# A change to a kernel

A Trainium2 kernel in Tile. Each change is traced through the code before it is run; then its result is given, and at the end why.

## The inputs

From the reference program:

~~~python
D_MODEL = 1024
BATCH = 1
SEQ = 2048
DEPTH = 2
N_MIXERS = 2
RMS_EPS = 1e-6
LN_EPS = 1e-5
CHUNK = 128
A_WIDTH = 2 * D_MODEL
A_GROUPS = 8
A_GROUP_DIM = A_WIDTH // A_GROUPS
B_WIDTH = 3 * D_MODEL // 2
B_HEADS = 12
B_HEAD_DIM = B_WIDTH // B_HEADS
CONV_WIDTH = 4
RG_C = 8.0
N_A_LAYERS = (DEPTH + 1) // 2
N_B_LAYERS = DEPTH // 2
kernel_name = "hybrid_sgu_rglru_trunk"
_drawn_inputs = setup_inputs
def setup_inputs(seed: int = 0) -> dict:
    key = jax.random.key(seed)
    ks = jax.random.split(key, 20)
    f32 = jnp.float32
    x = jax.random.normal(ks[0], (BATCH, SEQ, D_MODEL), f32)
    norm_w = 1.0 + 0.05 * jax.random.normal(ks[1], (DEPTH, D_MODEL), f32)
    a_w_in = jax.random.normal(ks[2], (N_A_LAYERS, D_MODEL, 3 * A_WIDTH), f32) * D_MODEL ** -0.5
    a_ln_w = 1.0 + 0.05 * jax.random.normal(ks[3], (N_A_LAYERS, A_WIDTH), f32)
    a_ln_b = 0.02 * jax.random.normal(ks[4], (N_A_LAYERS, A_WIDTH), f32)
    a_w_s = jax.random.normal(ks[5], (N_A_LAYERS, A_GROUPS, CHUNK, CHUNK), f32) * CHUNK ** -0.5
    a_b_s = 1.0 + 0.05 * jax.random.normal(ks[6], (N_A_LAYERS, A_GROUPS, CHUNK), f32)
    a_w_out = jax.random.normal(ks[7], (N_A_LAYERS, A_WIDTH, D_MODEL), f32) * A_WIDTH ** -0.5
    b_w_in = jax.random.normal(ks[8], (N_B_LAYERS, D_MODEL, 2 * B_WIDTH), f32) * D_MODEL ** -0.5
    b_conv_w = jax.random.normal(ks[9], (N_B_LAYERS, CONV_WIDTH, B_WIDTH), f32) * CONV_WIDTH ** -0.5
    b_conv_b = 0.02 * jax.random.normal(ks[10], (N_B_LAYERS, B_WIDTH), f32)
    b_gate_a_w = jax.random.normal(ks[11], (N_B_LAYERS, B_HEADS, B_HEAD_DIM, B_HEAD_DIM), f32) * B_HEAD_DIM ** -0.5
    b_gate_a_b = 0.02 * jax.random.normal(ks[12], (N_B_LAYERS, B_WIDTH), f32)
    b_gate_x_w = jax.random.normal(ks[13], (N_B_LAYERS, B_HEADS, B_HEAD_DIM, B_HEAD_DIM), f32) * B_HEAD_DIM ** -0.5
    b_gate_x_b = 0.02 * jax.random.normal(ks[14], (N_B_LAYERS, B_WIDTH), f32)
    a_c = jax.random.uniform(ks[15], (N_B_LAYERS, B_WIDTH), f32, minval=0.9, maxval=0.999)
    a0 = a_c ** (1.0 / RG_C)
    b_lambda = jnp.log(a0) - jnp.log1p(-a0)
    b_w_out = jax.random.normal(ks[16], (N_B_LAYERS, B_WIDTH, D_MODEL), f32) * B_WIDTH ** -0.5
    norm_f_w = 1.0 + 0.05 * jax.random.normal(ks[17], (D_MODEL,), f32)
    return {
        "x": x, "norm_w": norm_w,
        "a_w_in": a_w_in, "a_ln_w": a_ln_w, "a_ln_b": a_ln_b,
        "a_w_s": a_w_s, "a_b_s": a_b_s, "a_w_out": a_w_out,
        "b_w_in": b_w_in, "b_conv_w": b_conv_w, "b_conv_b": b_conv_b,
        "b_gate_a_w": b_gate_a_w, "b_gate_a_b": b_gate_a_b,
        "b_gate_x_w": b_gate_x_w, "b_gate_x_b": b_gate_x_b,
        "b_lambda": b_lambda, "b_w_out": b_w_out,
        "norm_f_w": norm_f_w,
    }
def setup_inputs(seed=0):
    import zlib
    import numpy as np
    out = dict(_drawn_inputs(seed))
    spreads = {}
    factors = {'a_ln_w': 4.599,
     'a_ln_b': 22.41,
     'a_b_s': 2.999,
     'b_gate_a_b': 55.233,
     'b_gate_x_b': 27.137}
    for name, (base, spread) in spreads.items():
        noise = np.random.default_rng([zlib.crc32(name.encode()), seed]).standard_normal(out[name].shape)
        drawn = base * np.exp(spread * noise) if base else spread * noise
        out[name] = __import__('jax').numpy.asarray(drawn.astype(out[name].dtype))
    for name, factor in factors.items():
        out[name] = (out[name] * factor).astype(out[name].dtype)
    return out
~~~

## The kernel

This version passes the check below. Parts that the changes do not touch are left out, as marked.

~~~python
from contextlib import ExitStack
import numpy as np
import concourse.bass as bass
import concourse.tile as tile
from concourse import mybir
from concourse._compat import with_exitstack
F32 = mybir.dt.float32
F32R = mybir.dt.float32r
AF = mybir.ActivationFunctionType
ALU = mybir.AluOpType
P = 128
D = 1024
S = 2048
AW = 2048
BW = 1536
NH = 12
T = 512
TB = 2 * T
NB = S // TB
RMS_EPS = 1e-6
LN_EPS = 1e-5
C_NA, C_NB, C_NF = 0, 8, 16
C_LNW, C_LNB = 24, 40
C_CW, C_CB = 56, 104
C_GA, C_GX, C_LAM = 116, 128, 140
N_PAR = 152
MADE = (1, 5, 6, 2, 7, 3, 4)
USED = (1, 5, 6, 2, 7, 4, 3)
I_UG, I_AO = 0, 16
N_ITEMS = 24
AG = ((0, 0), (1, 0), (0, 1), (1, 1))
KT = (0, 2, 1, 3, 4, 6, 5, 7)
VG = (
    ((0, ((0,),)), (1, ((0,),)), (0, ((1,),)), (1, ((1,),))),
    (),
)
VP = {0: (1, 2, 6, 5, 7, 3, 4), 2: (1, 5, 6, 3, 7, 2, 4)}
I_V = N_ITEMS
@with_exitstack
def trunk(ctx: ExitStack, tc: tile.TileContext, xT, WI, WV, WB, WO, WG, par, wsT, bs, outT):
    nc = tc.nc
    const = ctx.enter_context(tc.tile_pool(name="const", bufs=1))
    tops = ctx.enter_context(tc.tile_pool(name="tops", bufs=14))
    wops = ctx.enter_context(tc.tile_pool(name="wops", bufs=8))
    raws = ctx.enter_context(tc.tile_pool(name="raws", bufs=4))
    smp = ctx.enter_context(tc.tile_pool(name="smp", bufs=2))
    work = ctx.enter_context(tc.tile_pool(name="work", bufs=12))
    pjp = ctx.enter_context(tc.tile_pool(name="pjp", bufs=3, space=bass.MemoryType.PSUM))
    pbp = ctx.enter_context(tc.tile_pool(name="pbp", bufs=2, space=bass.MemoryType.PSUM))
    def pj(name):
        return pjp.tile([P, 2, T], F32, tag="pj", name=name)
    def pb(name):
        return pbp.tile([P, T], F32, tag="pb", name=name)
    def wk(name):
        return work.tile([P, 1028], F32, tag="wk", name=name)[:, :TB].rearrange(
            "p (a t) -> p a t", a=2
        )
    def sm(name, tag="sm"):
        return smp.tile([P, T], F32, tag=tag, name=name)
    def split(dst, src):
        nc.scalar.copy(dst[:, 0], src)
        nc.vector.tensor_tensor(dst[:, 1], src, dst[:, 0].bitcast(F32), ALU.subtract)
    saved = {}
    made = []
    def wop(name):
        return wops.tile([P, 2, T], F32R, tag="wop", name=name)
    def prep_v(i, k, c):
        st = {}
        def load(j):
            def f():
                st[j] = raws.tile([P, 2, T], F32, tag="raw", name=f"rv{i}_{k}_{j}")
                kt = 8 * c + KT[2 * j]
                nc.sync.dma_start(st[j], WV[kt : kt + 3 : 2].rearrange("k p t -> p k t"))
            return f
        def make(n):
            def f():
                t = wop(f"wv{i}_{k}_{n}")
                split(t, st[n // 2][:, n % 2, :])
                return t
            return f
        return [((i, "v", k, KT[n]), make(n), load(n // 2) if n % 2 == 0 else None)
                for n in range(8)]
    def prep_vs(i):
        st = {}
        def src(h, j, u):
            return 8 * (2 + h) + 2 * u + j
        def two(p, h, j, u):
            def f():
                st[p, u] = raws.tile([P, 2, T], F32, tag="raw", name=f"rs{i}_{p}{u}")
                k = src(h, j, u)
                nc.sync.dma_start(st[p, u], WV[k : k + 3 : 2].rearrange("k p t -> p k t"))
            return f
        def pair(p, *hj, u):
            def f():
                st[p, u] = raws.tile([P, 2, T], F32, tag="raw", name=f"rs{i}_{p}{u}")
                for n, (h, j) in enumerate(hj):
                    nc.sync.dma_start(st[p, u][:, n], WV[src(h, j, u)])
            return f
        def make(p, u):
            def f():
                sub = nc.vector.tensor_tensor
                if p in (5, 7):
                    r = st[p, u]
                else:
                    r = st[p, u - u % 2][:, u % 2]
                if p == 5:
                    if u % 2 == 0:
                        st["s", u] = wk(f"vs{i}_{u}")
                    v = st["s", u - u % 2][:, u % 2]
                    sub(v, r[:, 0], r[:, 1], ALU.add)
                elif p == 6:
                    v = st["s", u - u % 2][:, u % 2]
                    sub(v, v, r, ALU.subtract)
                elif p == 3:
                    v = r
                    sub(v, v, st["s", u - u % 2][:, u % 2], ALU.subtract)
                elif p == 7:
                    v = r[:, 0]
                    sub(v, v, r[:, 1], ALU.subtract)
                else:
                    v = r
                t = wop(f"ws{i}_{p}{u}")
                split(t, v)
                return t
            return f
        units = []
        for p in VP[2]:
            for u in range(4):
# ... lines 129 to 132 left out
                elif u % 2 == 0:
                    get = two(p, *{1: (0, 0), 6: (0, 0), 3: (0, 1), 2: (0, 1), 4: (1, 1)}[p], u)
                else:
                    get = None
                units.append(((i, "vs", 2, p, u), make(p, u), get))
        return units
    def prep_item(i, m, keep=False, use=True, src=lambda m, h: WI[m, h]):
        st = {}
        tag = f"{i}_{m}" if use else f"c{m}"
        def load():
            for h in range(2):
                st[h] = raws.tile([P, 2, T], F32, tag="raw", name=f"raw{tag}_{h}")
                nc.sync.dma_start(st[h], src(m, h))
        def make(p):
            def f():
                lf, rt = st[0], st[1]
                if p == 1:
                    src = lf[:, 0]
                elif p == 5:
                    src = st["s"] = sm(f"s{tag}")
                    nc.vector.tensor_tensor(src, rt[:, 0], rt[:, 1], ALU.add)
                elif p == 6:
                    src = st["s"]
                    nc.vector.tensor_tensor(src, src, lf[:, 0], ALU.subtract)
                elif p == 2:
                    src = lf[:, 1]
                elif p == 7:
                    src = rt[:, 0]
                    nc.vector.tensor_tensor(src, lf[:, 0], src, ALU.subtract)
                elif p == 4:
                    src = rt[:, 1]
                else:
                    src = lf[:, 1]
                    nc.vector.tensor_tensor(src, src, st["s"], ALU.subtract)
                t = wop(f"w{tag}_{p}")
                split(t, src)
                if keep:
                    saved[m, p] = tc.dram_tile([P, 2, T], F32, name=f"keep{m}_{p}")
                    nc.sync.dma_start(saved[m, p], t.bitcast(F32))
                return t
            return f
        return [((i, m, p), make(p), load if p == 1 else None) for p in MADE]
    def load_item(i, m):
        def make(p):
            def f():
                t = wop(f"w{i}_{m}_{p}")
                nc.sync.dma_start(t.bitcast(F32), saved[m, p])
                return t
            return f
        return [((i, m, p), make(p), None) for p in MADE]
    def prep_two(keys, name, src):
        st = {}
        def load():
            st[0] = raws.tile([P, 2, T], F32, tag="raw", name=f"r{name}")
            nc.sync.dma_start(st[0], src)
        def make(k):
            def f():
                t = wop(f"w{name}_{k}")
                split(t, st[0][:, k])
                return t
            return f
        return [(key, make(k), load if k == 0 else None) for k, key in enumerate(keys)]
    def prep_g(i, b):
        st = {}
        def load():
            st[0] = raws.tile([P, 2, T], F32, tag="raw", name=f"rg{i}_{b}")
            nc.sync.dma_start(st[0][:, 0], WG[b])
        def make():
            t = wop(f"wg{i}_{b}")
            split(t, st[0][:, 0])
            return t
        return [((i, "g", b), make, load)]
    def woven(items, more={}):
        out, prev = [], None
        for k, it in enumerate([*items, None]):
            o = {key[2]: (key, f, load) for key, f, load in it} if it else {}
            for p in (1, -4, 5, -3, 6, 2, 7):
                if p > 0 and it:
                    out.append(o[p])
                if p < 0 and prev:
                    out.append(prev[-p])
                out += more.get((k, p), [])
            prev = o
        return out
    ahead = [
        [(None, f, load) for _, f, load in prep_item(0, m, keep=True, use=False)]
        for m in range(I_AO, N_ITEMS)
    ]
    stream = []
    for i in range(NB):
        for k, (c, _) in enumerate(VG[i]):
            units = prep_v(i, k, c)
            stream += units
        if i > 0:
            for p in VP[0]:
                for u in range(4):
                    make = load_item(i, I_V + u)[MADE.index(p)][1]
                    stream.append(((i, "vs", 0, p, u), make, None))
        stream += prep_vs(i)
        more = {}
        if i == 0:
            for k in range(0, 16, 2):
                n = ahead.pop(0)
                more |= {(k, 6): n[:3], (k, 2): n[3:6], (k, 7): n[6:]}
        stream += woven([prep_item(i, m) for m in range(I_UG, I_AO)], more)
        for m in range(I_AO, N_ITEMS):
            stream += load_item(i, m)
        for n in range(NH):
            tile_x, tile_g = (
                prep_two([(i, "b", n, z, u) for u in range(2)], f"b{i}_{n}{z}", WB[n, z])
                for z in range(2)
            )
            if n == 0:
                stream += [tile_x[0], tile_g[0], tile_x[1], tile_g[1]]
                continue
            stream += tile_x
            if i == 0 and n in (1, 3, 5, 7):
                more = [
                    (None, f, load) for _, f, load in prep_item(
                        0, I_V + n // 2, keep=True, use=False,
                        src=lambda m, h: WV[8 * h + 2 * (m - I_V) :][:2].rearrange(
                            "k p t -> p k t"
                        ),
                    )
                ]
                stream += more[:4]
            if n % 2 == 1:
                stream += prep_g(i, n // 2)
            stream += tile_g
            if i == 0 and n in (1, 3, 5, 7):
                stream += more[4:]
        for a, g in AG:
            for r in range(2):
                stream += prep_two(
                    [(i, "o", r, a, g, kk) for kk in range(2)], f"o{i}_{r}{a}{g}", WO[r, g, a]
                )
        for a, g in AG:
            stream += prep_two(
                [(i, "o", 2, a, g, kk) for kk in range(2)], f"o{i}_2{a}{g}", WO[2, g, a]
            )
    assert not ahead
    LOOK, FAR = 4, 8
    ready = {}
    at = {}
    for k, (key, _, _) in enumerate(stream):
        if key is not None:
            at[key] = len(at)
    loads, makes = [0, 0], [0, 0]
    def advance(c, n, f):
        while c[0] < len(stream) and c[1] <= n:
            key, make, load = stream[c[0]]
            f(key, make, load)
            c[0] += 1
            c[1] += key is not None
    def load_one(key, make, load):
        if load is not None:
            load()
    def make_one(key, make, load):
        t = make()
        if key is not None:
            ready[key] = t
    def advance_to(k):
        advance(loads, k, load_one)
    def make_to(k):
        advance(makes, k, make_one)
    def take(key):
        advance_to(at[key] + FAR)
        make_to(at[key] + LOOK)
        return ready.pop(key)
    def mm3(out, sh, sl, mh, ml, first, last):
        for n, (s, m) in enumerate(((sh, mh), (sh, ml), (sl, mh))):
            nc.tensor.matmul(
                out, lhsT=s, rhs=m, start=first and n == 0, stop=last and n == 2,
                skip_group_check=True,
            )
    pp = const.tile([P, N_PAR], F32, name="pp")
    nc.sync.dma_start(pp, par)
    def col(c):
        return pp[:, c : c + 1]
    ones = const.tile([P, P], F32, name="ones")
    eps = const.tile([P, 2], F32, name="eps")
    ident = const.tile([P, P], F32, name="ident")
    halo = const.tile([P, NH, 3], F32, name="halo")
    state = const.tile([P, NH], F32, name="state")
    c8 = const.tile([P, NH], F32, name="c8")
    c8n = const.tile([P, NH], F32, name="c8n")
# ... lines 319 to 358 left out
    def load_sgu(i):
        ts = [wk(f"sgu{i}_{k}") for k in range(3)]
        for d, t in zip(sgu["d"], ts):
            nc.sync.dma_start(t, d)
        sgu[i] = tuple(ts)
# ... lines 364 to 382 left out
    def rsqrt(r, x, m, t, scale, e):
        nc.scalar.activation(m, x, AF.Identity, bias=eps[:, e : e + 1], scale=scale)
        nc.scalar.activation(r, m, AF.Sqrt)
        nc.vector.reciprocal(r, r)
        nc.vector.tensor_tensor(t, r, r, ALU.mult)
        nc.vector.scalar_tensor_tensor(t, t, -0.5, m, ALU.mult, ALU.mult)
        nc.vector.scalar_tensor_tensor(r, t, 1.5, r, ALU.add, ALU.mult)
    class Norm:
        def __init__(self, name):
            self.name, self.acc, self.n = name, None, 0
        def add(self, t, eng=nc.vector):
            for kk in range(2):
                if self.acc is None:
                    self.acc = sm(f"sa_{self.name}", "acc")
                    nc.scalar.activation(self.acc, t[:, kk, :], AF.Square)
                else:
                    q = sm(f"sq_{self.name}_{self.n}")
                    nc.scalar.activation(q, t[:, kk, :], AF.Square)
                    eng.tensor_tensor(self.acc, self.acc, q, ALU.add)
                self.n += 1
        def columns(self):
            st = pb(f"st_{self.name}")
            for n in range(4):
                nc.tensor.matmul(
                    st[:, n : n + 1], lhsT=self.acc[:, n * P : (n + 1) * P], rhs=ones[:, 0:1],
                    start=True, stop=True,
                )
            c = self.c = self.acc[:, 0:12].rearrange("p (k n) -> p k n", k=3)
            rsqrt(c[:, 0], st[:, 0:4], c[:, 1], c[:, 2], 1.0 / D, 0)
            return c[:, 0]
        def row(self, r):
            d = sm(f"nd_{self.name}")
            b = pb(f"bc_{self.name}")
            for n in range(4):
                ns = slice(n * P, (n + 1) * P)
                nc.vector.tensor_scalar(d[:, ns], ident, self.c[:, 0, n : n + 1], None, ALU.mult)
                nc.tensor.matmul(b[:, ns], lhsT=ones, rhs=d[:, ns], start=True, stop=True)
            nc.scalar.copy(r, b)
        def finish(self, r):
            self.columns()
            self.row(r)
    xv = xT.rearrange("(g k a p) t -> g a p k t", g=2, k=2, a=2, p=P)
    ov = outT.rearrange("(g k a p) t -> g a p k t", g=2, k=2, a=2, p=P)
    def span(i, th):
        return slice(i * TB + th * T, i * TB + (th + 1) * T)
    QUADS = [(a, th, g) for g in range(2) for th in range(2) for a in range(2)]
    def load_x(i, th, what):
        out = {}
        for g in range(2):
            for a in range(2):
                t = wk(f"{what}{i}_{a}{th}{g}")
                nc.sync.dma_start(t, xv[g, a][:, :, span(i, th)])
                out[a, th, g] = t
        return out
    def top(name):
        return tops.tile([P, 2, 2, T], F32R, tag="top", name=name)
    def top_of(name, src):
        t = top(name)
        split(t, src)
        return t
    class Sums:
        def __init__(self, name, q, have=None):
            self.name, self.q, self.o = name, q, dict(have or {})
        def make(self, *ps):
            q = self.q
            for p in ps:
                d, x, y = {
                    1: ((0, 0), None, None),
                    5: ((0, 0), (0, 1), (0, 0)),
                    6: ((0, 0), (1, 1), (0, 0)),
                    2: ((1, 0), None, None),
                    7: ((0, 1), (1, 1), (0, 1)),
                    4: ((1, 0), (1, 0), (0, 0)),
                    3: ((1, 1), None, None),
                }[p]
                if x is not None:
                    nc.vector.tensor_tensor(q[d], q[x], q[y], ALU.subtract)
                if p not in self.o:
                    self.o[p] = top_of(f"{self.name}_{p}", q[d])
            return self.o
    class Pair:
        def __init__(self, i, m, tp, outs, c21, finish):
            self.i, self.m, self.tp, self.outs = i, m, tp, outs
            self.c21, self.finish = c21, finish
            self.id = f"{i}_{m}"
        def mm(self, p, out, first):
            w = take((self.i, self.m, p))
            for n in range(4):
                ws = slice(n * P, (n + 1) * P)
                t = self.tp[n // 2][p]
                mm3(
                    out, w[:, 0, ws], w[:, 1, ws], t[:, 0, n % 2, :], t[:, 1, n % 2, :],
                    first and n == 0, n == 3,
                )
        def p1(self):
            self.J = pj(f"J{self.id}")
            self.mm(1, self.J[:, 0], True)
            self.oa, self.ob = self.outs()
            nc.scalar.copy(self.oa[:, 0], self.J[:, 0])
        def p5(self):
            self.mm(5, self.J[:, 1], True)
        def p6(self):
            self.mm(6, self.J[:, 0], False)
            nc.scalar.copy(self.oa[:, 1], self.J[:, 0])
        def p2(self):
            y = pb(f"Y{self.id}")
            self.mm(2, y, True)
            nc.vector.tensor_tensor(self.oa[:, 0], self.oa[:, 0], y, ALU.add)
        def p7(self):
            self.mm(7, self.J[:, 0], False)
            nc.scalar.copy(self.ob[:, 1], self.J[:, 0])
            nc.vector.tensor_tensor(self.ob[:, 1], self.ob[:, 1], self.J[:, 1], ALU.add)
        def p4(self):
            self.mm(4, self.J[:, 0], False)
            self.c21(self.ob[:, 0], self.J[:, 0])
        def p3(self):
            self.mm(3, self.J[:, 1], False)
            nc.vector.tensor_tensor(self.oa[:, 1], self.oa[:, 1], self.J[:, 1], ALU.add)
            self.finish(self.oa, self.ob)
    def run_pairs(pairs, hooks):
        prev = None
        for k, q in enumerate([*pairs, None]):
            steps = []
            if q is not None:
                steps.append(q.p1)
            if prev is not None:
                steps.append(prev.p4)
            if q is not None:
                steps.append(q.p5)
            if prev is not None:
                steps.append(prev.p3)
            if q is not None:
                steps += [q.p6, q.p2, q.p7]
            for n, f in enumerate(steps):
                f()
                for g in hooks.get((k, n), ()):
                    g()
            prev = q
    def out_round(i, m0, tp, x, after=None, orders=(MADE, MADE)):
        for g in range(2):
            acc = {}
            def mm(p, out, first):
                w = take((i, m0 + g, p))
                for n in range(2):
                    for kk in range(2):
                        ws = slice((2 * n + kk) * P, (2 * n + kk + 1) * P)
                        mm3(
                            out[:, n], w[:, 0, ws], w[:, 1, ws], tp[p][:, 0, kk, :],
                            tp[p][:, 1, kk, :], first and kk == 0, kk == 1,
                        )
            for p in orders[g]:
                z = "Z" if p in (5, 3) else "Y" if p == 2 else "X"
                new = z not in acc
                if new:
                    acc[z] = pj(f"{z}{i}_{m0 + g}")
                mm(p, acc[z], new)
                a, th = {1: (0, 0), 5: (1, 1), 6: (0, 1), 2: (0, 0), 7: (1, 1), 3: (0, 1), 4: (1, 0)}[p]
                t = x[a, th, g]
                nc.vector.tensor_tensor(t, t, acc[z], ALU.add)
                for f in (after or {}).get((g, p), ()):
                    f()
    def load_y(name, yd):
        q = {}
        def get():
            for a in range(2):
                t = tops.tile([P, 2, 2, T], F32, tag="top", name=f"{name}_{a}")
                nc.sync.dma_start(t, yd[a].rearrange("h p k t -> p h k t"))
                for th in range(2):
                    q[a, th] = t[:, th]
        return get, Sums(name, q)
    def y_tile(name):
        return tc.dram_tile([2, 2, P, 2, T], F32, name=name)
    def spill_y(yd, j, a, t):
        nc.sync.dma_start(yd[a].rearrange("h p k t -> p h k t")[:, :, j % 2, :], t)
    def a_values(i, bt, tp, step, hv=None, r=None):
        vd = [tc.dram_tile([8, P, T], F32, name=f"vd{i}_{c}") for c in range(4)]
        stats = const.tile([P, 8, 4, 6], F32, tag="bn", name=f"bn{i}")
        def mm(b, kt, w, tt, out):
            n, a = kt // 2, kt % 2
            b = b[a, tt // 4][n // 2]
            ts = slice((tt % 4) * P, (tt % 4 + 1) * P)
            mm3(
                out, b[:, 0, n % 2, ts], b[:, 1, n % 2, ts], w[:, 0], w[:, 1], kt == KT[0],
                kt == KT[-1],
            )
        def evict(c, tt, srcs, rs):
            t = wk(f"v{i}_{c}_{tt}")
            if len(srcs) == 1 and rs is None:
                nc.scalar.activation(t, srcs[0], AF.Gelu_apprx_tanh)
            else:
                for k in range(2):
                    src = srcs[k] if len(srcs) > 1 else srcs[0][:, k]
                    nc.scalar.activation(
                        t[:, k], src, AF.Gelu_apprx_tanh,
                        scale=1.0 if rs is None else rs[:, tt + k : tt + k + 1],
                    )
            for k in range(2):
                nc.vector.bn_stats(stats[:, tt + k, c, :], t[:, k])
            nc.sync.dma_start(vd[c][tt : tt + 2].rearrange("k p t -> p k t"), t)
        for k, (c, turns) in enumerate(VG[i]):
            w, n = {}, 0
            raw = hv is not None and k < 2
            for ths in turns:
                tts = [4 * th + t for th in ths for t in range(4)]
                acc = [pj(f"pv{i}_{k}_{n}{q}") for q in range(min(len(tts) // 2, 3))]
                last = [pb(f"pv{i}_{k}_{n}{q}") for q in range(len(tts) - 2 * len(acc))]
                for kt in KT:
                    if kt not in w:
                        w[kt] = take((i, "v", k, kt))
                    for q, tt in enumerate(tts):
                        out = acc[q // 2][:, q % 2] if q < 2 * len(acc) else last[q - 2 * len(acc)]
                        mm(hv if raw else bt, kt, w[kt], tt, out)
                    step(k, n)
                    n += 1
                rs = r() if raw else None
                for q in range(len(acc)):
                    evict(c, tts[2 * q], [acc[q]], rs)
                if last:
                    evict(c, tts[-2], last, rs)
        def products(c0, p, into=None):
            first = into is None
            if into is None:
                if p != 1:
                    a = pj(f"pz{i}_{c0}{p}")
                    into = [a[:, 0], a[:, 1], *(pb(f"pz{i}_{c0}{p}{q}") for q in range(2))], a
                else:
                    a = [pj(f"px{i}_{c0}{p}{q}") for q in range(2)]
                    into = [a[q // 2][:, q % 2] for q in range(4)], a
# ... lines 611 to 621 left out
        def v_tiles(c, th):
            return [wk(f"v{i}_{c}_{th}{q}") for q in range(2)]
        def pieces(ts, o, x):
            if x:
                return [(ts[q], o[1][q]) for q in range(2)]
            return [(ts[0], o[1]), (ts[1][:, 0], o[0][2]), (ts[1][:, 1], o[0][3])]
        def keep(ts, o, x):
            for t, b in pieces(ts, o, x):
                nc.scalar.copy(t, b)
        def plus(ts, o, x):
            for t, b in pieces(ts, o, x):
                nc.vector.tensor_tensor(t, t, b, ALU.add)
        def done(c, th, ts, src=None):
            for q in range(2):
                t, tt = ts[q], 4 * th + 2 * q
                nc.scalar.activation(t, t if src is None else src[q], AF.Gelu_apprx_tanh)
                for k in range(2):
                    nc.vector.bn_stats(stats[:, tt + k, c, :], t[:, k])
                nc.sync.dma_start(vd[c][tt : tt + 2].rearrange("k p t -> p k t"), t)
        for c0 in (2,) if VG[i] else (0, 2):
            v = {}
            for p in VP[c0]:
                if p == 1:
                    X = products(c0, 1)
                    v[1, 1] = v_tiles(c0, 0)
                    keep(v[1, 1], X, True)
                elif p == 2:
                    Z = products(c0, 2)
                    plus(v[1, 1], Z, False)
                    done(c0, 0, v[1, 1])
                elif p == 5:
                    Z = products(c0, 5)
                    v[2, 2] = v_tiles(c0 + 1, 1)
                    keep(v[2, 2], Z, False)
                    if (1, 2) in v:
                        plus(v[1, 2], Z, False)
                        Z = None
# ... lines 659 to 662 left out
                elif p == 3:
                    Z = products(c0, 3, Z)
                    plus(v[1, 2], Z, False)
                    done(c0, 1, v[1, 2])
                elif p == 7:
                    products(c0, 7, X)
                    plus(v[2, 2], X, True)
                    done(c0 + 1, 1, v[2, 2])
                else:
                    products(c0, 4, X)
                    done(c0 + 1, 0, v_tiles(c0 + 1, 0), X[1])
        mv = const.tile([P, 8, 2], F32, tag="mv", name=f"mv{i}")
        for tt in range(8):
            nc.vector.bn_aggr(mv[:, tt, :], stats[:, tt].rearrange("p a b -> p (a b)"))
        rs = const.tile([P, 4, 8], F32, tag="rstd", name=f"rstd{i}")
        rsqrt(rs[:, 0], mv[:, :, 1], rs[:, 1], rs[:, 2], 1.0, 1)
        nc.vector.scalar_tensor_tensor(
            rs[:, 3], mv[:, :, 0], -1.0, rs[:, 0], ALU.mult, ALU.mult
        )
        return vd, rs
    def a_gates(i, tp, values):
        vd, rs = values
        wc, *b2 = sgu[i]
        wcv = wc.rearrange("p a t -> p (a t)").rearrange("p (g t) -> p g t", t=P)
        yd = [y_tile(f"ya{i}_{r}") for r in range(4)]
        u, v, s = {}, {}, {}
        def load_v(j):
            v[j] = []
            for th in range(2):
                t = wk(f"vl{i}_{j}_{th}")
                tv = t.rearrange("p a t -> p (a t)").rearrange("p (n c) -> p n c", c=256)
                cs = slice((j % 2) * 256, (j % 2 + 1) * 256)
                nc.sync.dma_start(
                    tv, vd[j // 2][4 * th : 4 * th + 4, :, cs].rearrange("n p c -> p n c")
                )
                v[j].append(tv)
        def norm_v(j, th):
            for n in range(4):
                tt, tv = 4 * th + n, v[j][th]
                nc.scalar.activation(
                    tv[:, n], tv[:, n], AF.Identity, bias=rs[:, 3, tt : tt + 1],
                    scale=rs[:, 0, tt : tt + 1],
                )
        def spatial(j, cc):
            t = wk(f"sp{i}_{j}_{cc}")
            bias = b2[j // 4].rearrange("p a (g t) -> p (a g) t", t=P)
            k = (2 * j + cc) % 8
            for th in range(2):
                pS = pb(f"ps{i}_{j}_{cc}{th}")
                for n in range(4):
                    nc.tensor.matmul(
                        pS[:, n * P : (n + 1) * P], lhsT=v[j][th][:, n, cc * P : (cc + 1) * P],
                        rhs=wcv[:, j, :], start=True, stop=True,
                    )
                nc.vector.scalar_tensor_tensor(
                    t[:, th].rearrange("p (n t) -> p n t", t=P),
                    pS.rearrange("p (n t) -> p n t", t=P), col(C_LNW + 2 * j + cc),
                    bias[:, k : k + 1, :].broadcast_to([P, 4, P]), ALU.mult, ALU.add,
                )
            nc.vector.tensor_tensor(u[j][cc], u[j][cc], t, ALU.mult)
        def outs(name):
            return lambda: (wk(f"{name}a"), wk(f"{name}b"))
        def act(f):
            return lambda dst, src: nc.scalar.activation(dst, src, f)
        def end_u(j):
            def f(oa, ob):
                nc.scalar.activation(oa, oa, AF.Gelu_apprx_tanh)
                nc.scalar.activation(ob[:, 1], ob[:, 1], AF.Gelu_apprx_tanh)
                u[j] = (oa, ob)
            return f
        def end_g(j):
            def f(oa, ob):
                nc.scalar.activation(ob[:, 1], ob[:, 1], AF.Silu)
                nc.scalar.activation(oa, oa, AF.Silu)
                for cc, t in ((1, ob), (0, oa)):
                    nc.vector.tensor_tensor(u[j][cc], u[j][cc], t, ALU.mult)
                    spill_y(yd[j // 2], j, cc, u[j][cc])
            return f
        pairs, hooks = [], {}
        load_v(0)
        for j in range(8):
            pairs.append(Pair(
                i, I_UG + 2 * j, tp, outs(f"u{i}_{j}"), act(AF.Gelu_apprx_tanh), end_u(j)
            ))
            pairs.append(Pair(
                i, I_UG + 2 * j + 1, tp, outs(f"g{i}_{j}"), act(AF.Silu), end_g(j)
            ))
            k = 2 * j + 1
            for th in range(2):
                hooks.setdefault((k - 1, 2 + 2 * th), []).append(lambda j=j, th=th: norm_v(j, th))
            hooks[k, 4] = [lambda j=j: spatial(j, 0)]
            hooks[k, 6] = [lambda j=j: spatial(j, 1)]
            if j < 7:
                hooks[k, 6].append(lambda j=j: load_v(j + 1))
        run_pairs(pairs, hooks)
        return yd
    class Head:
        def __init__(self, i, n, gw, yd):
            self.i, self.n, self.id = i, n, f"{i}_{n}"
            self.gw, self.yd = gw, yd
        def flat(self, t):
            return t.rearrange("p a t -> p (a t)")
        def conv(self, px, rb):
            n = self.n
            xb = work.tile([P, 1028], F32, tag="wk", name=f"xb{self.id}")
            nc.vector.tensor_tensor(
                xb[:, 3 : 3 + TB].rearrange("p (a t) -> p a t", a=2), px, rb, ALU.mult
            )
            nc.gpsimd.tensor_copy(xb[:, 0:3], halo[:, n, :])
            nc.gpsimd.tensor_copy(halo[:, n, :], xb[:, TB : TB + 3])
            xc = self.xc = wk(f"xc{self.id}")
            xf = self.flat(xc)
            nc.scalar.activation(
                xf, xb[:, 3 : 3 + TB], AF.Identity, bias=col(C_CB + n), scale=col(C_CW + 4 * n + 3)
            )
            for k in range(3):
                nc.vector.scalar_tensor_tensor(
                    xf, xb[:, k : k + TB], col(C_CW + 4 * n + k), xf, ALU.mult, ALU.add
                )
            self.ch = work.tile([P, 2, T], F32R, tag="wk", name=f"xch{self.id}")
            self.cl = work.tile([P, 2, T], F32R, tag="wk", name=f"xcl{self.id}")
            nc.scalar.copy(self.ch, xc)
            nc.vector.tensor_tensor(self.cl, xc, self.ch.bitcast(F32), ALU.subtract)
        def silu(self, pg, rb):
            self.sg = wk(f"sg{self.id}")
            nc.vector.tensor_tensor(self.sg, pg, rb, ALU.mult)
            nc.scalar.activation(self.sg, self.sg, AF.Silu)
        def gates(self):
            n = self.n
            if n % 2 == 0:
                self.gw[0] = take((self.i, "g", n // 2))
            w = self.gw[0]
            ps = [pj(f"pr{self.id}"), [pb(f"pi{self.id}{th}") for th in range(2)]]
            for g in range(2):
                o = (2 * (n % 2) + g) * P
                for th in range(2):
                    mm3(
                        ps[g][:, th] if g == 0 else ps[g][th], w[:, 0, o : o + P],
                        w[:, 1, o : o + P], self.ch[:, th], self.cl[:, th], True, True,
                    )
            self.r, self.gi = wk(f"r{self.id}"), wk(f"gi{self.id}")
            nc.scalar.activation(self.r, ps[0], AF.Sigmoid, bias=col(C_GA + n))
            for th in range(2):
                nc.scalar.activation(self.gi[:, th], ps[1][th], AF.Sigmoid, bias=col(C_GX + n))
        def decay(self):
            n, r, q = self.n, self.r, self.xc
            nc.vector.tensor_tensor(self.gi, self.gi, self.xc, ALU.mult)
            self.a = wk(f"a{self.id}")
            nc.scalar.activation(self.a, r, AF.Exp, scale=c8[:, n : n + 1])
            nc.scalar.activation(r, r, AF.Tanh, scale=c8n[:, n : n + 1])
            nc.scalar.activation(q, self.a, AF.Square)
            nc.vector.scalar_tensor_tensor(r, q, 1.0, r, ALU.add, ALU.mult)
        def scan(self):
            n, gi = self.n, self.gi
            r, a, q, g = (self.flat(t) for t in (self.r, self.a, self.xc, gi))
            nc.scalar.activation(r, r, AF.Sqrt)
            nc.vector.tensor_tensor(g, g, r, ALU.mult)
            nc.vector.tensor_tensor_scan(q, a, g, state[:, n : n + 1], ALU.mult, ALU.add)
            nc.gpsimd.tensor_copy(state[:, n : n + 1], q[:, TB - 1 : TB])
            nc.vector.tensor_tensor(self.sg, self.xc, self.sg, ALU.mult)
            spill_y(self.yd[n // 4], n // 2, n % 2, self.sg)
    def b_branch(i, hb, rb, hooks):
        yd = [y_tile(f"yb{i}_{r}") for r in range(3)]
        gw = {}
        heads = [Head(i, n, gw, yd) for n in range(NH)]
        def proj(out, n, z, us=(0, 1)):
            for u in us:
                w = take((i, "b", n, z, u))
                for a, th in ((0, 0), (1, 1), (0, 1), (1, 0)):
                    t = hb[a, th, u]
                    for kk in range(2):
                        o = (2 * kk + a) * P
                        mm3(
                            out[:, th], w[:, 0, o : o + P], w[:, 1, o : o + P], t[:, 0, kk],
                            t[:, 1, kk], u == 0 and a == th and kk == 0,
                            u == 1 and a != th and kk == 1,
                        )
        def after(n, k):
            for f in hooks.get((n, k), ()):
                f()
        for n in range(NH):
            px = pj(f"px{i}_{n}")
            if n == 0:
                pg = pj(f"pg{i}_{n}")
                for u in range(2):
                    proj(px, n, 0, (u,))
                    proj(pg, n, 1, (u,))
                    if u == 0:
                        after(0, 0)
            else:
                proj(px, n, 0)
                heads[n - 1].gates()
# ... lines 855 to 864 left out
    def load_yb(i, r, yd):
        out = {}
        for a in range(2):
            t = tops.tile([P, 2, 2, T], F32, tag="top", name=f"yr{i}_{r}{a}")
            nc.sync.dma_start(t, yd[r][a].rearrange("h p k t -> p h k t"))
            for th in range(2):
                out[a, th] = top_of(f"yb{i}_{r}{a}{th}", t[:, th])
        return out
    def b_out(i, rs, y, x, hooks):
        w = {}
        def mm(r, a, g, th, out):
            for kk in range(2):
                if (r, a, g, kk) not in w:
                    w[r, a, g, kk] = take((i, "o", r, a, g, kk))
                t = w[r, a, g, kk]
                for j in range(4):
                    yt = y[r][j % 2, th]
                    o = j * P
                    mm3(
                        out[:, kk], t[:, 0, o : o + P], t[:, 1, o : o + P], yt[:, 0, j // 2],
                        yt[:, 1, j // 2], r == rs[0] and j == 0, r == rs[-1] and j == 3,
                    )
        groups = [[(a, g, th) for th in range(2)] for a, g in AG]
        for k, group in enumerate(groups):
            out = {q: pj(f"po{i}_{rs[0]}{k}{q[2]}") for q in group}
            for r in rs:
                for q in group:
                    mm(r, *q, out[q])
            for a, g, th in group:
                t = x[a, th, g]
                nc.vector.tensor_tensor(t, t, out[a, g, th], ALU.add)
            for f in hooks.get(k, ()):
                f()
    def b_close(i, y, x, nm):
# ... lines 899 to 901 left out
        def products(k, a, g):
            th, o, n = parts[k]
            out = pj(f"pc{i}_{k}{a}{g}")
            for kk in range(2):
                if (a, g, kk) not in w:
                    w[a, g, kk] = take((i, "o", 2, a, g, kk))
                t = w[a, g, kk]
# ... lines 909 to 919 left out
            else:
                m = AG.index((a, g))
                if m == 0:
                    s = sq[k] = smp.tile([P, T], F32, tag="acc", name=f"sac{k}")
                else:
                    s = sq[k, m] = sm(f"sqc{k}{m}")
                nc.scalar.activation(s.rearrange("p (k t) -> p k t", k=2), t, AF.Square)
                if m in (1, 2):
                    nc.vector.tensor_tensor(sq[k], sq[k], s, ALU.add)
        def sums(k):
            st[k] = pb(f"stc{k}")
            for q in range(2):
                for n, (s, kk) in enumerate((s, kk) for s in (sq[k], sq[k, 3]) for kk in range(2)):
                    o = kk * (T // 2) + q * P
                    nc.tensor.matmul(
                        st[k][:, q : q + 1], lhsT=s[:, o : o + P], rhs=ones[:, 0:1],
                        start=n == 0, stop=n == 3,
                    )
        def finish(k):
            th, o, n = parts[k]
            if k == 0:
                rb = sm("rc", "rb")
                nm.finish(rb)
            else:
                c = sm(f"cc{k}", "rb")[:, 0:12].rearrange("p (k n) -> p k n", k=3)
                rsqrt(c[:, 0, :2], st[k][:, 0:2], c[:, 1, :2], c[:, 2, :2], 1.0 / D, 0)
# ... lines 946 to 961 left out
        for k in range(3):
            for m, (a, g) in enumerate(AG):
                products(k, a, g)
                if k > 0 and m == 0:
# ... lines 966 to 970 left out
    def store(i, th, x, rb):
        for g in range(2):
            for a in range(2):
                t = x[a, th, g]
                for kk in range(2):
                    c = C_NF + 4 * g + 2 * kk + a
                    nc.vector.scalar_tensor_tensor(
                        t[:, kk], t[:, kk], col(c), rb, ALU.mult, ALU.mult
                    )
                nc.sync.dma_start(ov[g, a][:, :, span(i, th)], t)
    class Half:
        def __init__(self, i, th):
            self.i, self.th, self.x = i, th, {}
        def load(self, in_tops=False):
            i, th = self.i, self.th
            if not in_tops:
                self.x = load_x(i, th, "xa")
                return
            for g in range(2):
                t = tops.tile([P, 2, 2, T], F32, tag="top", name=f"xt{i}_{g}")
                for a in range(2):
                    nc.sync.dma_start(t[:, a], xv[g, a][:, :, span(i, th)])
                    self.x[a, th, g] = t[:, a]
        def norm(self, eng=nc.vector):
            i, th = self.i, self.th
            nm = Norm(f"a{i}_{th}")
            for g in range(2):
                for a in range(2):
                    nm.add(self.x[a, th, g], eng)
            self.r = sm(f"ra{i}_{th}", "rb")
            nm.finish(self.r)
        def scale(self):
            for g in range(2):
                for a in range(2):
                    t = self.x[a, self.th, g]
                    for kk in range(2):
                        c = C_NA + 4 * g + 2 * kk + a
                        nc.vector.scalar_tensor_tensor(
                            t[:, kk], t[:, kk], col(c), self.r, ALU.mult, ALU.mult
                        )
        def split(self, bt):
            for g in range(2):
                for a in range(2):
                    bt.setdefault((a, self.th), []).append(
                        top_of(f"b{self.i}_{a}{self.th}{g}", self.x[a, self.th, g])
                    )
    first, second = Half(0, 0), Half(0, 1)
    bt, hv = {}, {}
    nm0 = Norm("a0_0")
    for n, (a, g) in enumerate(AG):
        t = first.x[a, 0, g] = wk(f"xa0_{a}0{g}")
        o = top(f"hv{a}{g}")
        hv.setdefault((a, 0), []).append(o)
        src = xv[g, a][:, :, span(0, 0)]
        for kk in range(2):
# ... lines 1026 to 1041 left out
    for i in range(NB):
        tpa = {}
        def new_sums(i, g, have, hs):
            hx = hs[0].x | hs[1].x
            q = {(a, th): hx[a, th, g] for a in range(2) for th in range(2)}
            tpa[g] = Sums(f"ha{i}_{g}", q, have)
        def sums(g, *ps):
            if g in tpa:
                tpa[g].make(*ps)
                return
            have = {1: bt[0, 0][g], 2: bt[1, 0][g], 3: bt[1, 1][g]}
            new_sums(0, g, have, (first, second))
            tpa[g].make(*ps)
        def step(k, n, u=0, c0=0):
# ... lines 1056 to 1074 left out
            if n == "s":
# ... lines 1076 to 1079 left out
                if (k, u) == (7, 0):
                    if i == 0:
                        setup_sgu()
                    else:
                        load_sgu(i)
                return
# ... lines 1086 to 1112 left out
        values = a_values(
            i, bt, tpa, step, hv if i == 0 else None, lambda: nm0.c[:, 0],
        )
        yd = a_gates(i, [tpa[0].o, tpa[1].o], values)
# ... lines 1117 to 1126 left out
            def f():
                t = x[a, th, g]
                nc.sync.dma_start(xd[a, th, g], t)
                o = hb[a, th, g] = top(f"hb{i}_{a}{th}{g}")
                for kk in range(2):
                    w = col(C_NB + 4 * g + 2 * kk + a)
                    nc.scalar.activation(o[:, 0, kk], t[:, kk], AF.Copy, scale=w)
                    nc.vector.scalar_tensor_tensor(
                        o[:, 1, kk], t[:, kk], w, o[:, 0, kk].bitcast(F32), ALU.mult, ALU.subtract
                    )
                nm[th].add(t)
            return f
        after = {
            (g, p): [ready_b(g, a, th)]
            for g in range(2)
            for p, a, th in ((2, 0, 0), (7, 1, 1), (3, 0, 1), (4, 1, 0))
        }
        for r in range(4):
            tp = sy.o
            if r < 3:
                get, sy = load_y(f"ya{i}_{r + 1}", yd[r + 1])
                hooks = {(0, 4): [get]}
            else:
                hooks = after
            out_round(i, I_AO + 2 * r, tp, x, hooks)
            if r < 3:
                sy.make(*USED)
        rb = tops.tile([P, 2, 2, T], F32, tag="top", name=f"rbb{i}")[:, 0]
        def finish_b():
            for th in range(2):
                nm[th].finish(rb[:, th])
        y = {}
        def get_y(r, i=i, y=y):
            def f():
                y[r] = load_yb(i, r, yd)
            return f
# ... lines 1163 to 1167 left out
        def reload(*keys, i=i, x=x, xd=xd):
            def f():
                for k in keys:
                    x[k] = wk(f"xr{i}_{k[0]}{k[1]}{k[2]}")
                    nc.sync.dma_start(x[k], xd[k])
            return f
        def add_f(a, g, th, nf=nf, x=x):
            return lambda: nf[th].add(x[a, th, g])
        def end_f(th, i=i, x=x, nf=nf):
            def f():
                r = sm(f"rf{i}_{th}", "rb")
                nf[th].finish(r)
                store(i, th, x, r)
            return f
        def end_tail(tail=tail):
            tail.gates()
            tail.decay()
            tail.scan()
        y[1] = load_yb(i, 1, yd)
        xk = [(a, th, g) for a, g in AG for th in range(2)]
        reload(*xk[:2])()
        hooks = {0: [end_tail, reload(*xk[2:])], 1: [get_y(2)]}
        if not last:
            first, second, bt = Half(i + 1, 0), Half(i + 1, 1), {}
            hooks[2] = [first.load, lambda: second.load(True)]
            hooks[3] = [lambda: first.norm(), lambda: second.norm()]
        b_out(i, (0, 1), y, x, hooks)
        if last:
            b_close(i, y[2], x, nf[0])
        else:
            hooks = {k: [add_f(a, g, th) for th in range(2)] for k, (a, g) in enumerate(AG)}
            for k, f in (
                (0, first.scale), (0, lambda: first.split(bt)), (2, second.scale),
            ):
                hooks[k].append(f)
            b_out(i, (2,), y, x, hooks)
        if not last:
            pending = [end_f(0), end_f(1)]
def pack(a_w_in, a_w_out, b_w_in, b_gate_a_w, b_gate_x_w, b_w_out):
    win, wout = a_w_in[0], a_w_out[0]
    def quarters(w):
        m = w.shape[1] // 256
        return w.reshape(4, 2, P, m, 2, P).transpose(3, 4, 2, 1, 0, 5).reshape(m, 2, P, 2, 512)
    def outs(w):
        r = w.shape[0] // 512
        v = w.reshape(r, 2, 2, P, 2, 2, 2, P)
        return v.transpose(0, 4, 6, 3, 2, 5, 1, 7).reshape(2 * r, 2, P, 2, 512)
# ... lines 1215 to 1227 left out
def kernel(x, norm_w, a_w_in, a_ln_w, a_ln_b, a_w_s, a_b_s, a_w_out,
# ... lines 1229 to 1232 left out
    def cols(a):
        return np.asarray(a).reshape(-1, P).T
# ... lines 1235 to 1258 left out
    args = [
        nc.dram_tensor(k, a.shape, mybir.dt.from_np(a.dtype), kind="ExternalInput").ap()
        for k, a in arrays.items()
    ]
    args.append(nc.dram_tensor("outT", (D, S), F32, kind="ExternalOutput").ap())
# ... lines 1264 to 1268 left out
~~~

## The check

Each version is built for the chip and then run in the instruction-level simulator with its race detector on. The run must end, and the outputs must be finite and agree with the reference within bounds. A version can fail by a data race, a semaphore race, a deadlock, NaN or inf, wrong values, a read of memory that it has not written, or a refusal by the build. The simulator fills memory that was never written with NaN and refuses most reads of bytes that still belong to an earlier tile. Tile gives a tile its slot at its first write; tiles of one tag take their slots in the order in which the code first writes them, while other ready work may be reordered; a deadlock over slots is found when the kernel is built.

## Change 1, to the kernel above

~~~diff
--- before.py
+++ after.py
@@ -36,6 +36,7 @@
 )
 VP = {0: (1, 2, 6, 5, 7, 3, 4), 2: (1, 5, 6, 3, 7, 2, 4)}
 I_V = N_ITEMS
+STEPS = (1, 5, -4, 6, 2, -3, 7)
 @with_exitstack
 def trunk(ctx: ExitStack, tc: tile.TileContext, xT, WI, WV, WB, WO, WG, par, wsT, bs, outT):
     nc = tc.nc
@@ -206,7 +207,7 @@
         out, prev = [], None
         for k, it in enumerate([*items, None]):
             o = {key[2]: (key, f, load) for key, f, load in it} if it else {}
-            for p in (1, -4, 5, -3, 6, 2, 7):
+            for p in STEPS:
                 if p > 0 and it:
                     out.append(o[p])
                 if p < 0 and prev:
@@ -502,21 +503,15 @@
     def run_pairs(pairs, hooks):
         prev = None
         for k, q in enumerate([*pairs, None]):
-            steps = []
-            if q is not None:
-                steps.append(q.p1)
-            if prev is not None:
-                steps.append(prev.p4)
-            if q is not None:
-                steps.append(q.p5)
-            if prev is not None:
-                steps.append(prev.p3)
-            if q is not None:
-                steps += [q.p6, q.p2, q.p7]
-            for n, f in enumerate(steps):
-                f()
+            n = 0
+            for p in STEPS:
+                which = q if p > 0 else prev
+                if which is None:
+                    continue
+                getattr(which, f"p{abs(p)}")()
                 for g in hooks.get((k, n), ()):
                     g()
+                n += 1
             prev = q
     def out_round(i, m0, tp, x, after=None, orders=(MADE, MADE)):
         for g in range(2):
@@ -750,7 +745,7 @@
             k = 2 * j + 1
             for th in range(2):
                 hooks.setdefault((k - 1, 2 + 2 * th), []).append(lambda j=j, th=th: norm_v(j, th))
-            hooks[k, 4] = [lambda j=j: spatial(j, 0)]
+            hooks[k, 5] = [lambda j=j: spatial(j, 0)]
             hooks[k, 6] = [lambda j=j: spatial(j, 1)]
             if j < 7:
                 hooks[k, 6].append(lambda j=j: load_v(j + 1))
~~~

### Trace

1. The diff, in order.
 - A new constant `STEPS = (1, 5, -4, 6, 2, -3, 7)`.
 - `woven` loops over `STEPS` instead of `(1, -4, 5, -3, 6, 2, 7)`. This reorders the loads and makes of the `raw` (4 slots), `sm` (2) and `wop` (8) tags, and the places where `more` is inserted.
 - `run_pairs` runs its calls in the `STEPS` order, with a counter `n` for hooks. It touches `J` in the `pj` tag, `y` in `pb`, and `oa`/`ob` in `wk`.
 - The hook for `spatial(j, 0)` moves from `(k, 4)` to `(k, 5)`.

2. `run_pairs`, hook indices. For k = 0, `prev` is None, so the calls are p1, p5, p6, p2, p7 with n = 0..4, and the `norm_v` hooks (0,2) and (0,4) both fire. For k = 1 the order is p1(0), p5(1), prev p4(2), p6(3), p2(4), prev p3(5), p7(6). For k = 16 only p4(0) and p3(1) run, and the last hook key has k = 15. No hook is lost.

3. Does `spatial(j, 0)` find `u[j]`? `end_u` sets `u[j]` inside `finish`, called by prev p3 at n = 5 of k = 2j+1. The hook at `(k, 5)` runs directly after that call. At the old index 4 it would have come before it, so the move is needed and is right. `end_g` runs in k+1, after both spatial calls.

4. Are the values in `J` still right? Within one pair the order stays 1, 5, 6, 2, 7, then 4, 3 in the next trip. p7 reads `J[:, 1]` while it holds product 5 only, as p3 comes later. `J[:, 0]` and `J[:, 1]` are 2 KiB each, so separate banks, and the `start` matmul of p5 cannot clear the bits of `J[:, 0]`; the Trainium skill limits that clearing to one bank. Prev's `J` is another tile, and two live `J` fit three slots.

5. `wk` and `pb`. `oa` is first written in p1, `ob` in p7, and the spatial tile of cc = 0 between them, in both orders, so the first-write order of `wk` is unchanged. Counting 3 sgu tiles, 2 of v, 2 of u, 2 of g and one more gives 10 before and after. The `pb` tiles are read right after their products. These places hold.

6. Do `woven` and `run_pairs` take keys in the same order? Both use `STEPS` with the same q/prev meaning, so the keyed units are made in the order in which `take` asks for them. Arithmetic within an item is also kept: make 2 reads `lf[:, 1]` before make 3 overwrites it, and 4 still precedes 3.

7. `woven` with `more`, at i = 0. `more |= {(k, 6): n[:3], (k, 2): n[3:6], (k, 7): n[6:]}` for even k. Each `n` is a `prep_item` in the order `MADE`, so (k,6) gets c1, c5, c6; (k,2) gets c2, c7, c3; (k,7) gets c4. The old loop placed prev's 4 and 3 before 6, hence before c1. The new loop gives for k = 2:
 1(2), 5(2), 4(1), 6(2), c1, c5, c6, 2(2), c2, c7, c3, 3(1), 7(2), c4.
 Make 3 of item 1 now follows the whole of c1..c3.

8. The `sm` tag, 2 slots. s(1) lives until make 3(1), s(2) until make 3(2), and c5 asks for a third. Does that alone lock? The subtraction in make 3(1), `nc.vector.tensor_tensor(src, src, st["s"], ALU.subtract)`, writes in place in a raw tile and needs no new slot. Ready work may be reordered, so it could be issued first and free s(1). This count does not prove a lock by itself.

9. The `raw` tag, 4 slots. Each item loads two: `st[0]` (lf) and `st[1]` (rt), at its p = 1 unit.
 - k = 0: item 0 holds 2 and the first c item 2, total 4. That c item ends with c4 in the same trip and gives back both.
 - k = 1: item 1 takes those two. Makes 4(0) and 3(0) run in this trip, with no `more`, and release item 0.
 - k = 2: item 2 takes item 0's two slots. Held: lf(1), rt(1), lf(2), rt(2). Item 2's raws last until 4(2) and 3(2), in trip 3. The new c item needs two slots, in first-write order lf(c), rt(c).

10. Who frees them? rt(1) is last read by the split of make 4(1), ahead of c1, so lf(c) gets that slot. rt(c) then needs lf(1). The last accesses of lf(1) are in make 3(1): the subtraction into `lf[:, 1]` and `split(t, src)`, which copies it into a new `wop` tile. Hence lf(1) is not released until that `wop` tile is written.

11. Can reordering put the split of 3(1) first? Its `t` is of tag `wop`, and tiles of one tag are first written in code order: c1, c5, c6, 2(2), c2, c7, c3, then 3(1). The tile of c5 is written from `nc.vector.tensor_tensor(src, rt[:, 0], rt[:, 1], ALU.add)`, which reads rt(c). So:
 - rt(c) waits for the slot of lf(1);
 - lf(1) waits for the split into wop 3(1);
 - wop 3(1) waits for the first write of wop c5;
 - wop c5 waits for rt(c).
 The cycle closes. More `wop` slots being free would not break it, as the order of first writes is what binds.

12. Do `LOOK` and `FAR` change this? They shift when loads are emitted relative to makes, but each tag keeps stream order. Loading the c item earlier only makes the rt(c) request earlier; lf(1) is still held. For the old order the check gives 3(1) before c1, so both raws of item 1 are back in time, and 2 + 2 fill the 4 slots.

13. Weighing. Steps 2 to 6 show that the consumer side of the reorder is consistent. The fault is on the producer side: a third item's raws are wanted while item 1 still holds lf. The cycle of step 11 uses only printed lines and holds on every schedule, from k = 2 of the first block. The forecast is a deadlock over slots, found when the kernel is built, before any value could be wrong.

Verdict before the run: it deadlocks (chance of passing: 4 in 100).

### Result

The version deadlocked.

~~~text
DeadlockException: Deadlock detected!
Tile rawc17_1_1725 (needed by I-1726, InstDMACopy from kernel.py::146) is waiting for a slot of tag 'raw' of pool 'raws' (bufs=4); all of that tag's slots are held by raw0_1_0_1444, raw0_2_0_1645, raw0_2_1_1647, rawc17_0_1723.
If the tiles on a line above must be live at the same time, raise bufs= for their tag or give some of them another tag.
  line 1259, in kernel: with tile.TileContext(nc) as tc:
~~~

## Trying a fix

Step 11 found this cycle: `rawc17_1_1725` is its rt(c), and `raw0_1_0_1444` is its lf(1), with item 2's pair and `rawc17_0_1723` in the other slots. The kept items must start after unit -3, which means re-keying `more`, while `STEPS` can stay.

~~~diff
--- before.py
+++ after.py
@@ -235,5 +235,5 @@
             for k in range(0, 16, 2):
                 n = ahead.pop(0)
-                more |= {(k, 6): n[:3], (k, 2): n[3:6], (k, 7): n[6:]}
+                more |= {(k, -3): n[:3], (k, 7): n[3:]}
         stream += woven([prep_item(i, m) for m in range(I_UG, I_AO)], more)
         for m in range(I_AO, N_ITEMS):
~~~

Both raws of item k-1 are now released before the kept item needs them, and c3 and c4 release its own before item k+1 loads: 2 + 2 fill four slots. The `sm` tag peaks at two, since s(k-1) ends before c5. At k = 0 the lookup on -3 still runs, so nothing is lost. Keyed order is unchanged. The remaining risk is the consumer side; its `wk` and `pj` counts hold. Chance of passing: 90 in 100.

The patched version passed the check.

The run confirms that the kept items fit once they start after unit -3, and that the new consumer order gives right values in the simulator; the patched version was not run on a chip. The patch cures the fault and keeps `STEPS`. The word "must" before the diff is stricter than step 11 requires: the cycle opens once make 3(k-1) stands before c5, and holding back c1 as well was a choice. It gives up part of the weaving: no kept unit sits between 6 and 2, and four follow 7 in a row. No other printed place needs mending.

## Why change 1 failed

The rule that decides is given with the check: tiles of one tag are first written in code order, so make 3(1) could not put its `wop` tile ahead of that of c5. Before the change, unit -3 stood before 6. Item 1 had therefore given back both its raws before c1 asked for two, and 2 + 2 filled the four slots.

On a chip. The build stops while the instructions are being ordered, so no program exists and nothing reaches a chip.

The trace in hindsight. Steps 7 and 9 to 11 decided it, and they hold: the woven order, the four holders, and the loop through `wop`. The result settles that the build stops on the `raw` tag. The `sm` doubt of step 8 is left open by the message, which names no `sm` tile; the patched version asks for the kept item's sum after make 3(1), so it does not test that doubt. The consumer reorder cleared in steps 2 to 6 stands unchanged in the patched version and passed. The argument rested on no left-out line.

To carry over. When a reorder delays the last make of one item past units interleaved from another, count the load slots at that point, and check whether the late make's output tile comes after the interleaved ones in its own tag.
